# A change to a kernel

A Trainium2 kernel in Tile for eight cores. Each change is traced through the code before it is run; then its result is given, and at the end why.

## The inputs

From the reference program:

~~~python
D_MODEL = 1024
BATCH = 1
SEQ = 256
DEPTH = 2
GRID_W = 64
CTX_LEN = 256
HEAD_DIM = 64
N_HEADS = D_MODEL // 128
N_KV_HEADS = N_HEADS // 4
GQA_GROUP = N_HEADS // N_KV_HEADS
ATTN_WIDTH = N_HEADS * HEAD_DIM
KV_WIDTH = N_KV_HEADS * HEAD_DIM
WINDOW = 128
BLOCK = 128
ROPE_THETA = 10000.0
HYENA_ORDER = 2
HYENA_WIDTH = D_MODEL // 4
SHORT_CONV = 3
FILTER_BANDS = 16
FILTER_EMB = 2 * FILTER_BANDS + 1
FILTER_HIDDEN = 64
DECAY_TARGET = 1e-2
FAST_DECAY_PCT = 0.3
SLOW_DECAY_PCT = 1.5
FNET_WIDTH = D_MODEL // 4
FNET_GROUPS = 4
FNET_GROUP_DIM = FNET_WIDTH // FNET_GROUPS
N_BRANCHES = 3
Q_END = ATTN_WIDTH
K_END = Q_END + KV_WIDTH
V_END = K_END + KV_WIDTH
HY_END = V_END + (HYENA_ORDER + 1) * HYENA_WIDTH
FN_END = HY_END + FNET_WIDTH
IN_WIDTH = FN_END + N_BRANCHES * D_MODEL
D_FF = 256 * ((8 * D_MODEL // 3 + 255) // 256)
N_EXPERTS = 8
TOP_K = 2
EPS = 1e-6
kernel_name = "hybrid_dit_swa_hyena_fnet_moe"
~~~

The reference program's inputs, by name, type and shape, before any split over the cores:

~~~text
x: bfloat16 [1, 256, 1024]
c: bfloat16 [1, 1024]
ctx: bfloat16 [1, 256, 1024]
c_ctx: bfloat16 [1024]
w_ada: bfloat16 [2, 1024, 6144]
b_ada: bfloat16 [2, 6144]
norm1_g: bfloat16 [2, 1024]
norm2_g: bfloat16 [2, 1024]
w_in: bfloat16 [2, 1024, 4864]
q_norm_g: bfloat16 [2, 64]
k_norm_g: bfloat16 [2, 64]
attn_sink: bfloat16 [2, 8]
hy_conv_w: bfloat16 [2, 3, 1, 768]
hy_conv_b: bfloat16 [2, 768]
hy_filt_w1: bfloat16 [2, 33, 64]
hy_filt_b1: bfloat16 [2, 64]
hy_filt_freq1: bfloat16 [2, 64]
hy_filt_w2: bfloat16 [2, 64, 64]
hy_filt_b2: bfloat16 [2, 64]
hy_filt_freq2: bfloat16 [2, 64]
hy_filt_w3: bfloat16 [2, 64, 1024]
hy_bias: bfloat16 [2, 2, 256]
w_proj_attn: bfloat16 [2, 512, 1024]
w_proj_hyena: bfloat16 [2, 256, 1024]
w_proj_fnet: bfloat16 [2, 256, 1024]
w_out: bfloat16 [2, 1024, 1024]
ffn_w_gate: bfloat16 [1, 1024, 2816]
ffn_w_up: bfloat16 [1, 1024, 2816]
ffn_w_down: bfloat16 [1, 2816, 1024]
moe_router: bfloat16 [1, 1024, 8]
moe_w_gate: bfloat16 [1, 8, 1024, 2816]
moe_w_up: bfloat16 [1, 8, 1024, 2816]
moe_w_down: bfloat16 [1, 8, 2816, 1024]
~~~

## The kernel

This version passes the check below. Parts that the changes do not touch are left out, as marked.

~~~python
import math
import numpy as np
import concourse.bass as bass
from concourse import mybir
F32, F16, BF, I32 = mybir.dt.float32, mybir.dt.float16, mybir.dt.bfloat16, mybir.dt.int32
AF = mybir.ActivationFunctionType
ALU = mybir.AluOpType
AX = mybir.AxisListType
GROUPS = [list(range(8))]
D, L, FS, EPS = 1024, 256, 352, 1e-6
FCH = [(0, 128), (128, 128), (256, 96)]
FFS = 1.0 / 16.0
CAP = 96
NX = 80
FLIGHT = 4200
TWO_PI = 2.0 * math.pi
MAGIC = 1.5 * 2.0**23
def input_shard_spec():
    w = ("core_a", "core_b", "hbm")
    return {
        "x": (None, w, None),
        "ctx": (None, w, None),
# ... lines 23 to 50 left out
    def tp(m):
        return m.reshape(2, 128, -1).transpose(1, 0, 2)
# ... lines 53 to 89 left out
def kernel(tc, ins, outs):
# ... lines 91 to 100 left out
    with es:
        sb = es.enter_context(tc.sbuf_pool(name="sb", bufs=1))
        wpool = es.enter_context(tc.sbuf_pool(name="wp", bufs=1))
        mpool = es.enter_context(tc.sbuf_pool(name="mp", bufs=1))
        ps = es.enter_context(tc.psum_pool(name="ps", bufs=8))
        ET = mybir.EngineType
        es.enter_context(tc.manual_schedule(engines={ET.PE, ET.DVE, ET.Activation, ET.SP}))
        cnt = [0]
        def T(shape, dt, name, tag=None, bufs=None):
            cnt[0] += 1
            kw = {}
            if bufs:
                kw["bufs"] = bufs
            return sb.tile(shape, dt, name=f"{name}_{cnt[0]}", tag=tag or f"{name}_{cnt[0]}", **kw)
        def P(shape, dt=F32):
            cnt[0] += 1
            return ps.tile(shape, dt, name=f"ps_{cnt[0]}", tag="ps")
        def M(shape, dt, name, offset, bufs=1):
            cnt[0] += 1
            return mpool.tile(shape, dt, name=f"{name}_{cnt[0]}", tag=f"m_{name}", offset=offset, bufs=bufs)
        def W(shape, dt, name, offset):
            return wpool.tile(shape, dt, name=name, tag=name, offset=offset)
        V, A, G, PE = nc.vector, nc.scalar, nc.gpsimd, nc.tensor
        pid = nc.sync.partition_id()
        def bc(ap, shape):
            return ap.to_broadcast(shape)
        S, X = nc.sync, nc.scalar
# ... lines 128 to 133 left out
        S.dma_start(out=xs[0:32, :], in_=ins["x"][0])
        X.dma_start(out=identf[:], in_=id_d[:, :])
        S.dma_start(out=xs[32:64, :], in_=ins["ctx"][0])
        X.dma_start(out=cond[0:8, :], in_=ins["c"][0, :].rearrange("(k p) -> k p", p=128))
        X.dma_start(out=cond[8:16, :], in_=ins["c_ctx"][:].rearrange("(k p) -> k p", p=128))
        KB = 1024
# ... lines 140 to 143 left out
        S.dma_start(out=wa0[:], in_=ada[0, :, bass.ds(pid * 256, 256)].rearrange("(k p) c -> p k c", p=128))
# ... lines 145 to 148 left out
        S.dma_start(out=z66[:], in_=z66_d[:, :])
# ... lines 150 to 171 left out
        def hold(d, on):
            tc.add_manual_dep(d.ins, on.ins.name, mybir.DependencyInfo(mybir.DependencyClass.Sync, mybir.DependencyReason.DATA), reason="paced load")
        def bulk(dst, src, n=1, after=None):
            m = dst.shape[1] // n
            for i in range(n):
# ... lines 177 to 179 left out
                for e, sz in reversed(chain):
                    room -= sz
                    if room < 0:
                        if paced[0]:
                            hold(d, e)
                        break
                if after is not None:
                    hold(d, after)
                chain.append((d, size))
        def win_tile(l, offset):
            w = W([128, 8, 736], BF, f"win{l}", offset)
            src = ins["w_in"][l].rearrange("(k p) c -> p k c", p=128)
            def mixcols(after=None):
                for g in range(3):
                    bulk(w[:, :, 256 + 32 * g:288 + 32 * g], src[:, :, bass.ds(pid * 32 + (768 + 256 * g), 32)], after=after)
            def qkcols(after=None):
                bulk(w[:, :, 0:64], src[:, :, bass.ds(pid * 64, 64)], 1, after)
                bulk(w[:, :, 64:128], src[:, :, bass.ds((pid // 4) * 64 + 512, 64)])
                bulk(w[:, :, 128:192], src[:, :, bass.ds((pid // 4) * 64 + 640, 64)])
                bulk(w[:, :, 192:256], src[:, :, bass.ds((pid // 2) * 64 + 1536, 64)])
            def gatecols(after=None):
                bulk(w[:, :, 352:736], src[:, :, bass.ds(pid * 384 + 1792, 384)], 2, after=after)
            return w, mixcols, qkcols, gatecols
        win0, mixcols0, qkcols0, gatecols0 = win_tile(0, 24 * KB)
        S.dma_start(out=cwr[:], in_=ins["hy_conv_w"].rearrange("l j o (g c) -> (l j o) g c", g=3)[:, :, bass.ds(pid * 32, 32)])
        S.dma_start(out=cbrow[96:97].rearrange("p l (g c) -> p l g c", g=3), in_=ins["hy_conv_b"].rearrange("l (g c) -> l g c", g=3)[:, :, bass.ds(pid * 32, 32)].unsqueeze(0))
# ... lines 206 to 215 left out
        def proj_tile(l, offset):
            wp = W([128, 8, 1024], BF, f"wproj{l}", offset)
            wo = W([128, 8, 1024], BF, f"wout{l}", offset + 16 * KB)
            def load(after=None, late=None):
                bulk(wp[:, 4:6, :], ins["w_proj_hyena"][l].rearrange("(p b) c -> p b c", b=2), after=after)
                bulk(wp[:, 6:8, :], ins["w_proj_fnet"][l].rearrange("(p b) c -> p b c", b=2))
                bulk(wp[:, 0:4, :], ins["w_proj_attn"][l].rearrange("(p b) c -> p b c", b=4), 2)
                bulk(wo[:, 0:4], ins["w_out"][l].rearrange("(k p) c -> p k c", p=128)[:, 0:4], 2)
                bulk(wo[:, 4:8], ins["w_out"][l].rearrange("(k p) c -> p k c", p=128)[:, 4:8], 2, late)
            return wp, wo, load
        def load_wa1(after=None):
            bulk(wa1[:], ada[0, :, bass.ds(pid * 512 + 2048, 512)].rearrange("(k p) c -> p k c", p=128), 2, after)
        def load_wa2(after=None):
            bulk(wa2[:], ada[1, :, bass.ds(pid * 768, 768)].rearrange("(k p) c -> p k c", p=128), 4, after)
        fgu = W([128, 8, 2, FS], BF, "fgu", 68 * KB)
        fdn = W([128, 3, 1024], BF, "fdn", 80 * KB)
        def load_ffn(after=None):
            for q, n in enumerate(("ffn_w_gate", "ffn_w_up")):
                bulk(fgu[:, :, q, :], ins[n][0].rearrange("(k p) f -> p k f", p=128), 2, after)
            bulk(fdn[:, 0:2, :], ins["ffn_w_down"][0, 0:256].rearrange("(k p) c -> p k c", p=128))
            bulk(fdn[0:96, 2:3, :], ins["ffn_w_down"][0:1, 256:352].rearrange("o p c -> p o c"))
        wp0, wo0, load_proj0 = proj_tile(0, 36 * KB)
        win1, mixcols1, qkcols1, gatecols1 = win_tile(1, 92 * KB)
        def first_loads(after):
            hold(S.dma_start(out=w3[:], in_=ins["hy_filt_w3"].rearrange("l h (a c) -> (l h) a c", a=4)[:, :, bass.ds(pid * 32, 32)]), after)
            S.dma_start(out=core[:], in_=core_d[bass.ds(pid, 1)].rearrange("r p h f -> (r p) h f"))
            paced[0] = True
# ... lines 243 to 268 left out
        def rsqrt(dst, var, shape, tag):
            t_ = T(shape, F32, "nw" + tag, tag="nw" + tag, bufs=2)
            V.tensor_scalar(dst.bitcast(I32), var.bitcast(I32), -0.5, 1597463007.0, ALU.mult, ALU.add)
            for _ in range(2):
                V.tensor_tensor(t_[:], dst, dst, ALU.mult)
                V.scalar_tensor_tensor(t_[:], t_[:], -0.5, var, ALU.mult, ALU.mult)
                V.scalar_tensor_tensor(dst, t_[:], 1.5, dst, ALU.add, ALU.mult)
        RSQ = AF.Abs_reciprocal_sqrt
        def table(f):
            A.activation(wt[:], epsc[:], f)
        mods = T([128, 2, 6, 8, 2], F32, "mods")
        def ada_mm(dst, w, nch):
            p_ = P([128, nch, 4])
            for j in range(nch):
                for k in range(8):
                    PE.matmul(p_[:, j, :], w[:, k, 128 * j:128 * j + 128], cmov[:, k, :], start=(k == 0), stop=(k == 7))
            V.tensor_copy(dst, p_[:, :, 0:2])
            V.tensor_tensor(dst, p_[:, :, 2:4], dst, ALU.add)
        def xch(dst, src, pattern, kind, stream=None, sizes=None):
            ds, ss_ = (dst, src) if isinstance(dst, list) else ([dst], [src])
            kw = {"stream": stream} if stream else {}
            with tc.collective(replica_groups=GROUPS, shared_outs=ds, sems=1, **kw) as cc:
                (recv,) = cc.sems
                inc = 0
                for d_, s_ in zip(ds, ss_):
                    inc += cc.remote_dma_broadcast_einops(d_, s_, remote_sem=recv, sizes=sizes, **{kind: pattern})
                cc.wait_inc(recv, inc, acquire=ds)
        modA = T([128, 2, 2], F32, "modA")
        modAr = T([128, 8, 2, 2], F32, "modAr")
        def scale_vec(l, i):
            a = T([128, 2, 8], F32, "sv")
            g = vecT[:, 16 * i + 8 * l:16 * i + 8 * l + 8]
            V.scalar_tensor_tensor(a[:], mods[:, l, 3 * i + 1].rearrange("p k c -> p c k"), 1.0, bc(g.unsqueeze(1), [128, 2, 8]), ALU.add, ALU.mult)
            return a
        def ck(ap):
            return ap.rearrange("p c k t -> p (c k) t")
        def rms(x, nC):
            sq = T([128, nC, 8, 32], BF, "sq", tag="sq")
            sp = P([128, nC, 32])
            for hv in range(2):
                A.activation(sq[:, :, 4 * hv:4 * hv + 4], x[:, 0:nC, 4 * hv:4 * hv + 4], AF.Square)
                for k in range(4 * hv, 4 * hv + 4):
                    PE.matmul(sp[:], onesb[:], sq[:, :, k], start=(k == 0), stop=(k == 7))
            rstd = T([128, nC, 32], F32, "rstd", tag="rstd")
            A.activation(rstd[:], sp[:], RSQ, scale=1.0 / D, bias=epsc[:])
            return rstd
        h_i = [None, None]
        def shift_bc(l, i, nC):
            return bc(mods[:, l, 3 * i].rearrange("p k c -> p c k")[:, 0:nC].unsqueeze(3), [128, nC, 8, 32])
# ... lines 318 to 331 left out
        def warm(n, mov=None):
            pw = P([128, 512])
            for i in range(n):
                PE.matmul(pw[:], ident16[:], spec[:, 0:512] if mov is None else mov, start=True, stop=True)
# ... lines 336 to 371 left out
        def sin_stage(p_, s):
            t_ = T([128, 256], F32, "sn_t", tag="xa")
            V.tensor_scalar(t_[:], p_[:], fv[:, s:s + 1], fv[:, 2 + s:3 + s], ALU.mult, ALU.add)
            r_ = T([128, 256], F32, "sn_r", tag="xh")
            V.tensor_scalar(r_[:], t_[:], MAGIC, MAGIC, ALU.add, ALU.subtract)
            V.tensor_tensor(t_[:], t_[:], r_[:], ALU.subtract)
            o_ = T([128, 256], F32, "sn_o", tag="y1")
            A.activation(o_[:], t_[:], AF.Sin, scale=6.283185)
            return o_
# ... lines 381 to 399 left out
        hT = hT0
# ... lines 401 to 427 left out
        def spectra():
# ... lines 429 to 440 left out
            for l in range(2):
# ... lines 442 to 447 left out
                G.tensor_scalar(kb[:, 0:2], kb[:, 2:4], -1.0, None, ALU.mult)
                KA.append(ka)
                KBt.append(kb)
        def mods_rest(l, w, nch, m0):
            mb = T([128, nch, 2], F32, "modB")
            mr = T([128, 8, nch, 2], F32, "modBr")
            ada_mm(mb[:], w, nch)
            xch(mr[:], mb[:], "R p j c -> S p R j c", "repeat", stream="mod")
            def finish():
                V.tensor_tensor(mods[:, l, m0:].rearrange("p m k c -> p (m k) c").rearrange("p (r j) c -> p r j c", j=nch), mr[:],
                                bc(bT[:, l, m0:].rearrange("p m k -> p (m k)").rearrange("p (r j) -> p r j", j=nch).unsqueeze(3), [128, 8, nch, 2]), ALU.add)
            return finish
# ... lines 460 to 465 left out
        GC, GS, QG, SNK, HB, CD = [], [], [], [], [], []
        for l in range(2):
# ... lines 468 to 471 left out
            for hf in range(2):
# ... lines 473 to 476 left out
                for h in range(2):
                    G.tensor_tensor(sv[:, :, :, h], bc(rv[:, :, h].unsqueeze(1), [128, 2, 2, 16]), gv[:, :, :, 1 - h], ALU.mult)
            GC.append(gc)
            GS.append(gs)
            QG.append(g_)
            s_ = T([128, 2], F32, "snkf")
            G.tensor_copy(s_[:, 0:1], snk[:, l:l + 1])
            G.tensor_scalar(s_[:, 1:2], s_[:, 0:1], -1.0, None, ALU.mult)
            SNK.append(s_)
            cd = T([97, 3, 96], BF, "cd")
            G.memset(cd[96:97], 0.0)
            for j in range(3):
                V.tensor_scalar(cd[0:96, j], identf[0:96, 0:96], cwf[:, 3 * l + j:3 * l + j + 1], None, ALU.mult)
            G.tensor_copy(cd[96:97, 1], cbrow[96:97, l])
            CD.append(cd)
        def mixer(l, hT, win, wp, wo, xT, nC, after_half=None):
            t = 32 * nC
            n = 256 * nC
            q1 = 0 if nC == 2 else 1
            def mov(k):
                return hT[:, 0:nC, k]
# ... lines 498 to 529 left out
            for c in range(2):
                q0 = 0 if c < nC else 1
                hi = 256 if c < nC else 192
                p_ = P([128, 2, 256])
                for hf in range(2):
                    for k in range(8):
                        PE.matmul(p_[:, hf, 64 * q0:hi], hT[:, c, k, 128 * hf:128 * hf + 128], win[:, k, 64 * q0:hi], start=(k == 0), stop=(k == 7))
                qps.append(p_[:, :, 0:128].rearrange("p h (q d) -> p h q d", q=2))
                sqq = T([128, 2, 2, 64], F32, "sqq", tag="sqq", bufs=2)
                A.activation(sqq[:, :, q0:2], qps[c][:, :, q0:2], AF.Square)
                V.tensor_reduce(ss[:, c, :, q0:2], sqq[:, :, q0:2], AX.X, ALU.add)
                A.activation(v16[:, c, :, 0:hi - 128], p_[:, :, 128:hi], AF.Copy)
                qk_norm(c, q0)
            pc = P([128, 2 * nC, 96])
# ... lines 544 to 553 left out
            gps = {}
            def gates(b, lo=0, hi=8):
                if lo == 0:
                    gps[b] = P([128, n])
                for k in range(lo, hi):
                    PE.matmul(gps[b][:], win[:, k, 352 + 128 * b:480 + 128 * b], mov(k), start=(k == 0), stop=(k == 7))
                if hi == 8:
                    A.activation(gth[:, :, b].rearrange("p s (c t) -> p s c t", c=nC), gps[b][:].rearrange("p (c s t) -> p s c t", c=nC, t=32), AF.Tanh, scale=0.5)
            def hy_forward(o, z, z16):
                tb = T([128, nC, 2, 32], F32, "tb", tag="tb")
                G.tensor_tensor(tb[:].rearrange("p c h f -> p (c h) f"), z.rearrange("p c h f -> p (c h) f"), bc(HBf[l][:, o].unsqueeze(1), [128, 2 * nC, 32]), ALU.mult)
                pz = P([128, 4, nC, 32])
                for s, off in enumerate([0, 128, 256, 384]):
                    for hf in range(2):
                        PE.matmul(pz[:, s], dft[:, hf, off:off + 128], z16[:, :, hf, :], start=(hf == 0), stop=(hf == 1))
                return tb, pz
            def hy_spectrum(o, pz):
                kav = KA[l][:, :, 32 * o:32 * o + 32]
                kbv = KBt[l][:, :, 32 * o:32 * o + 32]
                y1 = T([128, 4, nC, 32], F32, "y1", tag="y1")
                y2 = T([128, 4, nC, 32], F32, "y2", tag="y2")
                V.tensor_tensor(y1[:], pz[:], bc(kav.unsqueeze(2), [128, 4, nC, 32]), ALU.mult)
                V.tensor_tensor(y2[:, 0:2], pz[:, 2:4], bc(kbv[:, 0:2].unsqueeze(2), [128, 2, nC, 32]), ALU.mult)
                V.tensor_tensor(y2[:, 2:4], pz[:, 0:2], bc(kbv[:, 2:4].unsqueeze(2), [128, 2, nC, 32]), ALU.mult)
                y16 = T([128, 4, nC, 32], F16, "y16", tag="y16")
                V.tensor_tensor(y16[:], y1[:], y2[:], ALU.add)
                return y16
            def hy_inverse(o, y16, tb, dst):
                pi = P([128, 2, nC, 32])
                for hf in range(2):
                    for s in range(4):
                        PE.matmul(pi[:, hf], idft[:, s, 128 * hf:128 * hf + 128], y16[:, s], start=(s == 0), stop=(s == 3))
                zn = T([128, nC, 2, 32], F32, "zn", tag="zn", bufs=2)
                V.tensor_tensor(zn[:], pi[:].rearrange("p h c f -> p c h f"), tb[:], ALU.add)
                V.tensor_tensor(dst, zn[:], uc[:, :, :, 32 * o:32 * o + 32], ALU.mult)
            def scores(c):
                nk = 512 if c == 0 else 256
                sps = []
                for hf in range(2):
                    s_ = P([128, nk])
                    PE.matmul(s_[:], qT[:, c, 128 * hf:128 * hf + 128], kTf[:, 512 - nk:512], start=True, stop=(c == 1))
                    if c == 0:
                        o_ = 128 * (1 - hf)
                        PE.matmul(s_[:, o_:o_ + 128], identb[:], maskb[:, hf], start=False, stop=True)
                    sps.append(s_)
                return sps
            def softmax(c, sps):
# ... lines 601 to 613 left out
            def normalise(c, pp, sm, es_):
                nk = 512 if c == 0 else 256
                V.tensor_tensor(sm[:], sm[:], es_[:], ALU.add)
                V.reciprocal(sm[:], sm[:])
                for hf in range(2):
                    V.tensor_scalar(pp[:, hf, 0:nk], pp[:, hf, 0:nk], sm[:, hf:hf + 1], None, ALU.mult)
            def flip(c, pp):
                nkc = 4 if c == 0 else 2
                pt = P([128, 2, nkc, 128], F16)
                for hf in range(2):
                    for kc in range(nkc):
                        PE.transpose(pt[:, hf, kc], pp[:, hf, 128 * kc:128 * kc + 128], ident16[:])
                pT = M([128, 2, 4, 128], F16, "pT", 16384, bufs=2)
                V.tensor_copy(pT[:, 0, 0:nkc], pt[:, 0])
                A.activation(pT[:, 1, 0:nkc], pt[:, 1], AF.Copy)
                return pT
            oT = P([64, 2, 256])
            def weigh(c, pT):
                nkc = 4 if c == 0 else 2
                for kc in range(nkc):
                    kg = kc + 4 - nkc
                    PE.matmul(oT[:, c].rearrange("p (h q) -> p h q", h=2), v16[:, kg // 2, kg % 2, 0:64], pT[:, :, kc], start=(kc == 0), stop=(kc == nkc - 1))
# ... lines 636 to 738 left out
        def gate_vec(l, i, c_):
            gt = T([128, 2, 8], F32, "gt")
            V.tensor_scalar(gt[:], mods[:, l, 3 * i + 2].rearrange("p k c -> p c k"), c_, None, ALU.mult)
            return gt
        def resid(xT, y, gt, nC):
            xn = T([128, nC, 8, 32], F32, "xn", tag="xn", bufs=2)
            gv = gt[:, 0:nC].rearrange("p c k -> p (c k)").unsqueeze(2)
            V.tensor_tensor(ck(xn[:]), ck(y[:]), bc(gv, [128, 8 * nC, 32]), ALU.mult)
            V.tensor_tensor(xn[:], xn[:], xT[:, 0:nC], ALU.add)
            return xn
        HBf = []
        for l in range(2):
            hb = T([128, 2, 32], F32, "hbf")
            G.tensor_copy(hb[:], hbias[:, l])
            HBf.append(hb)
        def reduce_tokens(send, nC):
            rc = T([128, 8, nC, 8, 32], F16, "rc", tag="hT")
            xch(rc[:].rearrange("p r c k t -> p r (c k t)"), send[:].rearrange("p s c k t -> p s (c k t)"), "R p S f -> S p R f", "rearrange")
            p_ = P([128, nC, 8, 32])
            for r in range(8):
                PE.matmul(p_[:].rearrange("p c k t -> p (c k t)"), ident16[:], rc[:, r].rearrange("p c k t -> p (c k t)"), start=(r == 0), stop=(r == 7))
            return p_
# ... lines 761 to 780 left out
        for hv in range(2):
# ... lines 782 to 791 left out
            xch(rc.rearrange("p r c k t -> p r (c k t)"), send[:].rearrange("p s c k t -> p s (c k t)"), "R p S f -> S p R f", "rearrange", stream=f"ff{hv}")
            rcs.append(rc)
        table(RSQ)
        gt2 = gate_vec(0, 1, 1.0 / FFS)
# ... lines 796 to 805 left out
        def load_egu(e):
            w = W([128, 8, 2, FS], BF, f"egu{e}", e * 11264)
            nc.sync.dma_start(out=w[:, :, 0, :], in_=ins["moe_w_gate"][0, e].rearrange("(k p) f -> p k f", p=128))
            nc.sync.dma_start(out=w[:, :, 1, :], in_=ins["moe_w_up"][0, e].rearrange("(k p) f -> p k f", p=128))
            egu[e] = w
        wp1, wo1, load_proj1 = proj_tile(1, 24 * KB)
        load_proj1()
        gu, wd = {}, {}
        GU_OFF = [0, 8, 16, 56, 68, 76, 84, 92, 24, 32, 40]
        WD_OFF = [64, 100, 48, 52, 0, 4, 8, 12, 16, 20, 56]
        ew = [ins[n][0, 0] for n in ("moe_w_gate", "moe_w_up", "moe_w_down")]
        def load_gu(i, off, sfx="", after=None):
            w = M([128, 8, 2, 256], BF, "gux", 4224) if sfx else W([128, 8, 2, 256], BF, f"gu{i}", off)
            for q in range(2):
                (S.dma_start if sfx else bulk)(w[:, :, q], ew[q][:, 256 * i:256 * i + 256].rearrange("(k p) f -> p k f", p=128), **({} if sfx else dict(after=after)))
            return w
        def load_wd(i, off, sfx="", after=None):
            w = M([128, 2, 1024], BF, "wdx", 12416) if sfx else W([128, 2, 1024], BF, f"wd{i}", off)
            (S.dma_start if sfx else bulk)(w[:], ew[2][256 * i:256 * i + 256].rearrange("(k p) c -> p k c", p=128), **({} if sfx else dict(after=after)))
            return w
        def half_gu(i, q, after=None):
            if i not in gu:
                gu[i] = W([128, 8, 2, 256], BF, f"gu{i}", GU_OFF[i] * KB)
            bulk(gu[i][:, :, q], ew[q][:, 256 * i:256 * i + 256].rearrange("(k p) f -> p k f", p=128), after=after)
        def get_gu(i, after=None):
            gu[i] = load_gu(i, GU_OFF[i] * KB, after=after)
        def get_wd(i, after=None):
            wd[i] = load_wd(i, WD_OFF[i] * KB, after=after)
        get_gu(0, fs_i)
        a11 = scale_vec(1, 0)
        hT3 = norm_mod(x2, 1, 0, 2, a11)
        get_gu(1, h_i[0])
        get_gu(2)
        get_gu(3)
        get_wd(0)
        get_gu(4)
        get_gu(5)
        a21 = scale_vec(1, 1)
        gt3 = gate_vec(1, 1, 0.5)
        shc = T([128, 8], F16, "shc")
        V.tensor_copy(shc[:], mods[:, 1, 3, :, 0])
        psr = P([8, 128], F16)
        PE.transpose(psr[:], shc[:], ident16[:])
        shr = T([8, 128], F16, "shr")
        A.activation(shr[:], psr[:], AF.Copy)
        pcr = P([32, 8])
        for k in range(8):
            PE.matmul(pcr[:], shc[:, k:k + 1].to_broadcast([128, 32]), rtr[:, k], start=(k == 0), stop=(k == 7))
        rtc = T([32, 8], F32, "rtc")
        V.tensor_copy(rtc[:], pcr[:])
        sq3 = T([128, 8, 32], BF, "sq3", tag="sq")
        xa3 = T([128, 8, 32], F16, "xa3", tag="h")
        def start_norm(hv, x):
            r = slice(4 * hv, 4 * hv + 4)
            A.activation(sq3[:, r], x[:, 0, r], AF.Square)
            V.tensor_tensor(xa3[:, r], x[:, 0, r], bc(a21[:, 0, r].unsqueeze(2), [128, 4, 32]), ALU.mult)
        x3 = mixer(1, hT3, win1, wp1, wo1, x2, 1, start_norm)
        hm = T([32, 1024], F16, "hm", tag="th", bufs=2)
        hall = T([128, 4096], F16, "hall", tag="hT")
        actx = hall[:, 2048:3808].rearrange("p (i n) -> p i n", i=22)
        hall = hall[:, 0:2048].rearrange("p (b f) -> p b f", b=2)
        ssp, plg = P([32, 1]), P([32, 8])
        pth = []
        def rows(q):
            pth.append(P([32, 4, 128], F16))
            for k in range(4):
                PE.transpose(pth[q][:, k], xa3[:, 4 * q + k], ident16[:])
        rows(0)
        for k in range(8):
            PE.matmul(ssp[:], sq3[:, k], onesb[:, 0:1], start=(k == 0), stop=(k == 7))
        for k in range(8):
            PE.matmul(plg[:], xa3[:, k], rtr[:, k], start=(k == 0), stop=(k == 7))
        rows(1)
        V.tensor_copy(hm[:, 0:512], pth[0][:].rearrange("p k d -> p (k d)"))
        rs3 = T([32, 1], F32, "rs3")
        A.activation(rs3[:], ssp[:], RSQ, scale=1.0 / D, bias=epsc[0:32])
        hm_i = A.activation(hm[:, 512:1024], pth[1][:].rearrange("p k d -> p (k d)"), AF.Copy)
        table(AF.Tanh)
        cmb = T([32, 8, 3], F32, "cmb")
        lg = T([32, 8], F32, "lg")
        V.scalar_tensor_tensor(lg[:], plg[:], rs3[:], rtc[:], ALU.mult, ALU.add)
        m8 = T([32, 8], F32, "m8")
        V.max(m8[:], lg[:])
        V.tensor_scalar(cmb[:, :, 0], lg[:], m8[:, 1:2], None, ALU.subtract)
        cm_i = V.scalar_tensor_tensor(cmb[:, :, 1], lg[:], m8[:, 0:1], cmb[:, :, 0], ALU.subtract, ALU.add)
        G.tensor_copy(cmb[:, :, 2], rs3[:].to_broadcast([32, 8]))
        cin = T([128, 2, 3], F32, "cin")
        xch(hall[:, :, 0:512], hm[:, 0:512], "R (a b) f -> S (R a) b f", "repeat", sizes={"b": 2}, stream="ha")
        xch(cin[:], cmb[:], "R (a b) S f -> S (R a) b f", "rearrange", sizes={"b": 2}, stream="cmb")
        xch(hall[:, :, 512:1024], hm[:, 512:1024], "R (a b) f -> S (R a) b f", "repeat", sizes={"b": 2}, stream="hb")
        half_gu(7, 1, hm_i)
        flight[0] = 2 * FLIGHT
        for i in range(8, 11):
            get_gu(i)
        for i in range(1, 11):
            get_wd(i)
        ovs = M([128, 2, 1024], F16, "ovs", 16512)
        G.memset(ovs[:], 0.0)
        gtrow = T([CAP, 512], F16, "gtrow", tag="v16")
        x3r = T([64, 2, 256], F32, "x3r", tag="xT")
        def shift_rows(n):
            ph = [P([128, 4, n]) for _ in range(2)]
            for q in range(2):
                PE.matmul(ph[q][:], shr[:], bc(ident16[0:8, 4 * q:4 * q + 4].unsqueeze(2), [8, 4, n]), start=True, stop=False)
            return ph
        def gather(ph, sel, hg):
            for q in range(2):
                for k in range(4):
                    for b in range(2):
                        PE.matmul(ph[q][:, k], hall[:, b, 512 * q + 128 * k:512 * q + 128 * k + 128], sel[:, b], start=False, stop=(k == 3 and b == 1))
                if q == 0:
                    V.tensor_copy(hg[:, 0:4], ph[q][:])
                else:
                    A.activation(hg[:, 4:8], ph[q][:], AF.Copy)
        px3 = P([64, 2, 256])
        def turn_x3(lo, hi):
            for k in range(lo, hi):
                q = (k // 2) % 2
                PE.transpose(px3[32 * q:32 * q + 32, k // 4, 128 * (k % 2):128 * (k % 2) + 128], x3[:, 0, k], identf[:])
        turn_x3(0, 2)
        ph = shift_rows(CAP)
        pgt = P([CAP, 512])
        for k in range(4):
            dg = T([128, 128], F16, "dg", tag="gcd", bufs=2)
            V.tensor_scalar(dg[:], identf[:], gt3[:, 0, k:k + 1], None, ALU.mult)
            PE.matmul(pgt[:, 128 * k:128 * k + 128], ones16[:, 0:CAP], dg[:], start=True, stop=True)
        mk = T([128, 3], F16, "mk")
        V.memset(mk[:, 0:1], 0.0)
        V.tensor_scalar(mk[:, 1:3], cin[:, :, 0], 0.0, None, ALU.is_ge)
        mr = T([128, 2], F32, "mr")
        V.scalar_tensor_tensor(mr[:], cin[:, :, 0], 0.0, cin[:, :, 2], ALU.is_ge, ALU.mult)
        ppos = P([128, 4])
        PE.matmul(ppos[:, 0:2], tri16, mk[:, 1:3], start=True, stop=False)
        PE.matmul(ppos[:, 0:2], ones16[:], mk[:, 0:2], start=False, stop=True)
        PE.matmul(ppos[:, 2:4], ones16[:], mk[:, 1:3], start=True, stop=True)
        turn_x3(2, 8)
        sel = T([128, 2, CAP], F16, "sel", tag="z16")
        for b in range(2):
            V.tensor_scalar(sel[:, b], iota[:, 0:CAP], ppos[:, b:b + 1], mr[:, b:b + 1], ALU.is_equal, ALU.mult)
        hg = T([128, 8, CAP], F16, "hg", tag="xh")
        gather(ph, sel, hg)
        pos = T([128, 4], F32, "pos")
        V.tensor_copy(pos[:], ppos[:])
        cw = T([128, 2], F32, "cw")
        A.activation(cw[:], cin[:, :, 1], AF.Tanh, scale=0.5)
        V.scalar_tensor_tensor(cw[:], cw[:], 1.0, mk[:, 1:3], ALU.add, ALU.mult)
        def weighted(p, n, tag):
            w = T([128, 2, n], F16, "selw", tag=tag)
            for b in range(2):
                V.tensor_scalar(w[:, b], iota[:, 0:n], p[:, b:b + 1], cw[:, b:b + 1], ALU.is_equal, ALU.mult)
            return w
        def turn(w, n, tag):
            pst = P([n, 256], F16)
            for b in range(2):
                PE.transpose(pst[:, 128 * b:128 * b + 128], w[:, b], ident16[:])
            r = T([n, 256], F16, "swT", tag=tag)
            A.activation(r[:], pst[:], AF.Copy)
            return r
        ntok = T([128, 1], F32, "ntok")
        V.tensor_tensor(ntok[:], pos[:, 2:3], pos[:, 3:4], ALU.add)
        nti = T([128, 1], I32, "nti")
        V.tensor_copy(nti[:], ntok[:])
        selw = weighted(pos, CAP, "zo")
        act = M([128, 22, CAP], F16, "acte", 0)
        def overflow():
            for q, lo in enumerate(range(CAP, 256, NX)):
                pos2 = T([128, 2], F32, f"pos2{q}")
                V.tensor_scalar(pos2[:], pos[:, 0:2], -float(lo), None, ALU.add)
                selx = T([128, 2, NX], F16, "selx", tag="tb")
                for b in range(2):
                    V.tensor_scalar(selx[:, b], iota[:, 0:NX], pos2[:, b:b + 1], mr[:, b:b + 1], ALU.is_equal, ALU.mult)
                swx = turn(weighted(pos2, NX, "rn"), NX, "fT")
                hgx = T([128, 8, NX], F16, "hgx", tag="uc")
                gather(shift_rows(NX), selx, hgx)
                for i in range(11):
                    w = load_gu(i, None, f"x{q}")
                    pgx = P([NX, 2, 256])
                    for k in range(8):
                        PE.matmul(pgx[:], hgx[:, k], w[:, k], start=(k == 0), stop=(k == 7))
                    tx = T([NX, 256], F32, "tx", tag="y1")
                    A.activation(tx[:], pgx[:, 0], AF.Tanh, scale=0.5)
                    V.scalar_tensor_tensor(tx[:], tx[:], 1.0, pgx[:, 0], ALU.add, ALU.mult)
                    ax = T([NX, 256], F16, "ax", tag="y16")
                    V.scalar_tensor_tensor(ax[:], tx[:], 0.5 * FFS, pgx[:, 1], ALU.mult, ALU.mult)
                    pax = P([128, 2, NX], F16)
                    for j in range(2):
                        PE.transpose(pax[:, j], ax[:, 128 * j:128 * j + 128], ident16[0:NX, 0:NX])
                    V.tensor_copy(actx[:, 2 * i:2 * i + 2], pax[:])
                pyx = [P([NX, 512]) for _ in range(2)]
                for i in range(11):
                    w = load_wd(i, None, f"x{q}")
                    for j in range(2):
                        for h in range(2):
                            PE.matmul(pyx[h][:], actx[:, 2 * i + j], w[:, j, 512 * h:512 * h + 512], start=(i + j == 0), stop=(i == 10 and j == 1))
                yx = T([NX, 1024], F16, "yx", tag="zz")
                for h in range(2):
                    V.tensor_copy(yx[:, 512 * h:512 * h + 512], pyx[h][:])
                pdx = P([128, 8, NX], F16)
                for k in range(8):
                    PE.transpose(pdx[:, k], yx[:, 128 * k:128 * k + 128], ident16[0:NX, 0:NX])
                dx = T([128, 8, NX], F16, "dx", tag="ff")
                V.tensor_tensor(dx[:], pdx[:], bc(gt3[:, 0].unsqueeze(2), [128, 8, NX]), ALU.mult)
                pbx = P([NX, 1024], F16)
                for k in range(8):
                    PE.transpose(pbx[:, 128 * k:128 * k + 128], dx[:, k], ident16[:])
                yx = T([NX, 1024], F16, "yx", tag="zz")
                V.tensor_copy(yx[:], pbx[:])
                for h in range(2):
                    for b in range(2):
                        p_ = P([128, 512])
                        PE.matmul(p_[:], swx[:, 128 * b:128 * b + 128], yx[:, 512 * h:512 * h + 512], start=True, stop=True)
                        dst = ovs[:, b, 512 * h:512 * h + 512]
                        V.tensor_tensor(dst, p_[:], dst, ALU.add)
        for i in range(11):
            w = gu[i]
            pp_ = P([128, 2, 2, CAP])
            for j in range(2):
                for q in range(2):
                    for k in range(8):
                        PE.matmul(pp_[:, q, j], w[:, k, q, 128 * j:128 * j + 128], hg[:, k], start=(k == 0), stop=(k == 7))
            th = T([128, 2, CAP], F32, "the", tag="sqq", bufs=2)
            A.activation(th[:], pp_[:, 0], AF.Tanh, scale=0.5)
            V.scalar_tensor_tensor(th[:], th[:], 1.0, pp_[:, 0], ALU.add, ALU.mult)
            V.scalar_tensor_tensor(act[:, 2 * i:2 * i + 2], th[:], 0.5 * FFS, pp_[:, 1], ALU.mult, ALU.mult)
            if i == 0:
                swT = turn(selw, CAP, "uT")
                V.tensor_copy(x3r[:], px3[:])
                A.activation(gtrow[:], pgt[:], AF.Copy)
        yd = T([128, 4, CAP], F16, "yd", tag="y1")
        ye = T([CAP, 1024], F16, "ye", tag="xa")
        psx = {}
        ya = [T([CAP, 512], F16, f"ya{j}", tag=["oF", "oA"][j]) for j in range(2)]
        def down_rows(j, lo, hi):
            py0 = P([CAP, 512])
            for i in range(lo, hi):
                PE.matmul(py0[:], act[:, i], wd[i // 2][:, i % 2, 0:512], start=(i == lo), stop=(i == hi - 1))
            V.tensor_tensor(ya[j][:], py0[:], gtrow[:], ALU.mult)
        down_rows(0, 0, 16)
        cnt_reg = nc.values_load(nti[0:1, 0:1], min_val=0, max_val=256)
        with tc.If(cnt_reg > CAP):
            overflow()
        pt = P([CAP, 512], F16)
        pd = {}
        def down(dc, lo=0, hi=22):
            if lo == 0:
                pd[dc] = P([128, CAP])
            p_ = pd[dc]
            for i in range(lo, hi):
                PE.matmul(p_[:], wd[i // 2][:, i % 2, 128 * dc:128 * dc + 128], act[:, i], start=(i == 0), stop=(i == 21))
            if hi < 22:
                return
            if dc % 2:
                V.tensor_scalar(yd[:, dc - 4], p_[:], gt3[:, 0, dc:dc + 1], None, ALU.mult)
            else:
                A.activation(yd[:, dc - 4], p_[:], AF.Copy, scale=gt3[:, 0, dc:dc + 1])
        down(4, 0, 16)
        down(5, 0, 16)
        down_rows(1, 16, 22)
        V.tensor_tensor(ye[:, 0:512], ya[0][:], ya[1][:], ALU.add)
        def flip_rows(lo, hi):
            for c in range(lo, hi):
                PE.transpose(pt[:, 128 * c:128 * c + 128], yd[:, c], ident16[:])
            V.tensor_copy(ye[:, 512 + 128 * lo:512 + 128 * hi], pt[:, 128 * lo:128 * hi])
        def add_overflow(h):
            psx[h] = [P([128, 512]) for _ in range(2)]
            for b in range(2):
                PE.matmul(psx[h][b][:], ident16[:], ovs[:, b, 512 * h:512 * h + 512], start=True, stop=False)
        rc = T([128, 2, 2, 512], F16, "rc", tag="hT")
        def scatter(h):
            send = M([128, 2, 512], F16, f"send{h}", 4224 + 2048 * h)
            for b in range(2):
                PE.matmul(psx[h][b][:], swT[:, 128 * b:128 * b + 128], ye[:, 512 * h:512 * h + 512], start=False, stop=True)
            V.tensor_copy(send[:, 0], psx[h][0][:])
            A.activation(send[:, 1], psx[h][1][:], AF.Copy)
            xch(rc[:, h], send[:], "R (S a) b f -> S (R a) b f", "rearrange", sizes={"a": 16}, stream=f"s{h}")
        og = W([64, 8, 2, 256], BF, "og", 84 * KB)
        def finish(h):
            pf = P([64, 256])
            for i in range(4):
                q, b = i // 2, i % 2
                z0 = 33 - 32 * q - b
                PE.matmul(pf[:], zsel[:, z0:z0 + 64], rc[:, h, b, 256 * q:256 * q + 256], start=(i == 0), stop=(i == 3))
            ob = T([64, 256], BF, f"ob{h}", tag=["oH", "qT"][h])
            V.tensor_tensor(ob[:], pf[:], x3r[:, h], ALU.add)
            xch(og[:, :, h], ob[:], "R p f -> S p R f", "repeat", stream=f"o{h}")
        down(4, 16)
        add_overflow(0)
        down(5, 16)
        scatter(0)
        down(6)
        add_overflow(1)
        flip_rows(0, 2)
        down(7)
        flip_rows(2, 4)
        scatter(1)
        for h in range(2):
            finish(h)
        ov = out[0].rearrange("(r t) (h q f) -> h q t r f", t=32, h=2, q=2)
        for h in range(2):
            for q in range(2):
                [S, X][q].dma_start(out=ov[h, q], in_=og[32 * q:32 * q + 32, :, h])
~~~

## The check

Each version is built for the chip and then run in the instruction-level simulator with its race detector on. The run must end, and the outputs must be finite and agree with the reference within bounds. A version can fail by a data race, a semaphore race, a deadlock, NaN or inf, wrong values, a read of memory that it has not written, or a refusal by the build. The simulator fills memory that was never written with NaN and refuses most reads of bytes that still belong to an earlier tile. Tile gives a tile its slot at its first write; tiles of one tag take their slots in the order in which the code first writes them, while other ready work may be reordered; a deadlock over slots is found when the kernel is built.

## Change 1, to the kernel above

~~~diff
--- before.py
+++ after.py
@@ -1040,7 +1040,7 @@
             for i in range(lo, hi):
                 PE.matmul(py0[:], act[:, i], wd[i // 2][:, i % 2, 0:512], start=(i == lo), stop=(i == hi - 1))
             V.tensor_tensor(ya[j][:], py0[:], gtrow[:], ALU.mult)
-        down_rows(0, 0, 16)
+        down_rows(0, 0, 18)
         cnt_reg = nc.values_load(nti[0:1, 0:1], min_val=0, max_val=256)
         with tc.If(cnt_reg > CAP):
             overflow()
@@ -1058,9 +1058,9 @@
                 V.tensor_scalar(yd[:, dc - 4], p_[:], gt3[:, 0, dc:dc + 1], None, ALU.mult)
             else:
                 A.activation(yd[:, dc - 4], p_[:], AF.Copy, scale=gt3[:, 0, dc:dc + 1])
-        down(4, 0, 16)
-        down(5, 0, 16)
-        down_rows(1, 16, 22)
+        down(4, 0, 18)
+        down(5, 0, 18)
+        down_rows(1, 18, 22)
         V.tensor_tensor(ye[:, 0:512], ya[0][:], ya[1][:], ALU.add)
         def flip_rows(lo, hi):
             for c in range(lo, hi):
@@ -1078,6 +1078,7 @@
             V.tensor_copy(send[:, 0], psx[h][0][:])
             A.activation(send[:, 1], psx[h][1][:], AF.Copy)
             xch(rc[:, h], send[:], "R (S a) b f -> S (R a) b f", "rearrange", sizes={"a": 16}, stream=f"s{h}")
+        ob_i = []
         og = W([64, 8, 2, 256], BF, "og", 84 * KB)
         def finish(h):
             pf = P([64, 256])
@@ -1086,11 +1087,11 @@
                 z0 = 33 - 32 * q - b
                 PE.matmul(pf[:], zsel[:, z0:z0 + 64], rc[:, h, b, 256 * q:256 * q + 256], start=(i == 0), stop=(i == 3))
             ob = T([64, 256], BF, f"ob{h}", tag=["oH", "qT"][h])
-            V.tensor_tensor(ob[:], pf[:], x3r[:, h], ALU.add)
+            ob_i.append(V.tensor_tensor(ob[:], pf[:], x3r[:, h], ALU.add))
             xch(og[:, :, h], ob[:], "R p f -> S p R f", "repeat", stream=f"o{h}")
-        down(4, 16)
+        down(4, 18)
         add_overflow(0)
-        down(5, 16)
+        down(5, 18)
         scatter(0)
         down(6)
         add_overflow(1)
@@ -1103,4 +1104,4 @@
         ov = out[0].rearrange("(r t) (h q f) -> h q t r f", t=32, h=2, q=2)
         for h in range(2):
             for q in range(2):
-                [S, X][q].dma_start(out=ov[h, q], in_=og[32 * q:32 * q + 32, :, h])
+                hold([S, X][q].dma_start(out=ov[h, q], in_=og[32 * q:32 * q + 32, :, h]), ob_i[1])
~~~

### Trace

1. The diff, hunk by hunk.
 - `down_rows(0, 0, 16)` becomes `down_rows(0, 0, 18)`: PSUM tile `py0`, `act[:, 0..17]`, `wd[0..8]`, result in `ya[0]`.
 - `down(4, 0, 16)`, `down(5, 0, 16)` and `down_rows(1, 16, 22)` become bounds 18: tiles `pd[4]`, `pd[5]`, a second `py0`, `ya[1]`.
 - `ob_i = []` is a new Python list.
 - In `finish`, the handle of the DVE add into `ob` is appended to `ob_i`.
 - `down(4, 16)` and `down(5, 16)` become `down(4, 18)` and `down(5, 18)`.
 - The four output DMAs on S and X are wrapped in `hold(..., ob_i[1])`, a Sync edge each.

2. Do the two halves of the row product still cover 22 chunks exactly once? The first call runs i=0..17: i=0 has `start=(i == lo)` true, i=9 has neither flag, i=17 has `stop=(i == hi - 1)`. The second call runs i=18 (start), 19, 20, 21 (stop). 18 + 4 = 22, with no gap or repeat. `wd[i // 2][:, i % 2, ...]` reaches `wd[8]` row 1 at i=17 and `wd[9]` row 0 at i=18, then `wd[10]` row 1 at i=21. All eleven exist. Each partial is scaled by `gtrow`, and `ye[:, 0:512]` adds both, so the sum is unchanged apart from fp16 rounding of a different partition of it.

3. Do the column products survive? `down(4, 0, 18)` allocates `pd[4]` because lo is 0, runs i=0 with start and i=1..17 without flags, and returns since 18 < 22. `down(4, 18)` skips the allocation, runs 18..21, with stop at 21, then evacuates by `A.activation`, dc being even. `down(5, ...)` is the same and evacuates on DVE. A leftover 16 in one call would double count; both resumptions carry 18. Arithmetic closes.

4. Could an open group in `pd[4]` be cleared by another start in its bank? The groups open together are `pd[4]`, `pd[5]`, the second `py0`, and `psx[0]`. The Trainium skill's PSUM page says a starting matmul clears the bits over its whole bank and quadrants. Every `P` call makes its own tile under tag "ps" with `bufs=8`, and a tile is padded to one bank, so no two live ones share a bank. The order of first writes is unchanged: `py0`, the overflow tiles, `pd[4]`, `pd[5]`, second `py0`, `psx[0]` twice, and so on.

5. Are eight slots still enough? `pt` is first written in `flip_rows(0, 2)`, so before that the live set is `pd[4]`, `pd[5]`, `py0`, then two `psx[0]`. After `scatter(0)` the set is `pd[6]` and `psx[1]` twice besides releases, then `pt`, `pd[7]`. Even with no release among `pd[4]`, `pd[5]`, `psx[0]` (2), `pd[6]`, `psx[1]` (2) and `pt` the total is 8, and `py0` is released by the DVE multiply issued before them. The change moves no allocation. No slot cycle arises.

6. Is `act[:, 16]` and `act[:, 17]` written before the earlier reads? The expert loop writes `act[:, 2 * i:2 * i + 2]`; i=8 writes chunks 16 and 17, and the whole loop to i=10 stands above `down_rows(0, 0, 18)`. Tile derives the PE wait on that DVE write. Closed.

7. Is `wd[8]` loaded, and can its load depend on something now behind PE? `get_wd(i)` for 1..10 stands well above the loop. `WD_OFF[8]` is 16, a 4 KiB tile (2 x 1024 x 2 bytes) at 16..20 KiB. That overlaps `gu[2]` at 16..24 KiB, whose last readers are the i=2 matmuls, ahead of `down_rows` in PE order. So the load becomes free before PE reaches i=16. Its pacing in `bulk` is partly left out, but the printed holds name only earlier loads or `after`, none of them the changed matmuls. The loads stand before the `If`, so moving the wait on `wd[8]` in front of the branch puts PE behind a load already in the queue, not behind one inside the block.

8. Does the overflow branch touch what the longer prefix uses? `overflow()` loads into "gux" at 4224..12416 and "wdx" at 12416..16512 in `mpool`, and writes `ovs`, `actx` and work tags. `act` ends at 22 x 96 x 2 = 4224 bytes, so it meets none of these. `ya[0]` uses tag "oF", which no printed line of the branch takes, and the `pd` tiles are opened after it. Not disturbed.

9. Are the new handles of the right kind? `hold` uses `d.ins` and `on.ins.name`. `bulk` is given `after=hm_i`, an `A.activation` handle, and holds the load on it; here a DVE handle takes that place. For the `d` side, `first_loads` passes `S.dma_start(...)` directly. `X.dma_start` is the same call on the other queue. `ob_i` has two entries when the last loop runs, since `for h in range(2): finish(h)` precedes it, so index 1 is valid. `finish` closes over `ob_i`, which is defined before the calls.

10. Can the Sync edges form a cycle? The output DMA for h=0 now waits for the second `ob` add. That add needs `pf` of `finish(1)`, thus `rc[:, 1]` received from `scatter(1)` on all cores, and `x3r`. All of that, and the broadcasts, is written above the output DMAs. Nothing upstream of the add reads `out` or waits for an output DMA, on this core or on a peer. S and X hold back only the final stores, with no later instruction behind them. No cycle.

11. Does the edge replace the wait that makes `og` valid? The store reads `og[..., h]`, written by remote DMA; the order comes from `cc.wait_inc(recv, inc, acquire=ds)` in `xch`. The hold is an additional edge onto a different producer, the DVE add of this core, and removes no tracked dependency. The second `ob` add finishing says nothing about arrivals from peers, but the acquire still stands for each `og[:, :, h]`. No race and no unwritten read follows.

12. Weighing: the bounds are consistent in all five calls, and the extra edges only delay the last stores. The riskiest new access is the read of `wd[8]` and `act[:, 16:18]` by the first row group, closed by `get_wd(i)` over 1..10 and the expert loop both standing ahead of it. No fault was found; the version is expected to pass, with small residual doubt about left-out lines of `bulk`.

Verdict before the run: it passes the check (chance of passing: 95 in 100).

### Result

The version passed the check.

## Why change 1 passed

A near version deadlocked:

~~~text
concourse.bass_interp.DeadlockException: Deadlock detected!
Tile rc_532_3177 (needed by I-3195, InstRemoteDMABroadcastHostgenTriggerAnt from kernel.py::290) is waiting for a slot of tag 'hT' of pool 'sb' (bufs=1); all of that tag's slots are held by hall_297_1768.
Tile ps_363_2417 (needed by I-2408, BassTileConditionalBlock from kernel.py::1060) is waiting for a slot of tag 'ps' of pool 'ps' (bufs=8); only 2 of that tag's slots are held (by ps_357_2348, ps_358_2361), but this control-flow block can't start until as many are free as its body uses.
If the tiles on a line above must be live at the same time, raise bufs= for their tag or give some of them another tag.
[cut]
~~~

From that version to this one:

~~~diff
--- before.py
+++ after.py
@@ -1036,4 +1036,14 @@
         psx = {}
         ya = [T([CAP, 512], F16, f"ya{j}", tag=["oF", "oA"][j]) for j in range(2)]
+        def down_rows(j, lo, hi):
+            py0 = P([CAP, 512])
+            for i in range(lo, hi):
+                PE.matmul(py0[:], act[:, i], wd[i // 2][:, i % 2, 0:512], start=(i == lo), stop=(i == hi - 1))
+            V.tensor_tensor(ya[j][:], py0[:], gtrow[:], ALU.mult)
+        down_rows(0, 0, 18)
+        cnt_reg = nc.values_load(nti[0:1, 0:1], min_val=0, max_val=256)
+        with tc.If(cnt_reg > CAP):
+            overflow()
+        pt = P([CAP, 512], F16)
         pd = {}
         def down(dc, lo=0, hi=22):
@@ -1049,20 +1059,8 @@
             else:
                 A.activation(yd[:, dc - 4], p_[:], AF.Copy, scale=gt3[:, 0, dc:dc + 1])
-        def down_rows(j, lo, hi):
-            py0 = P([CAP, 512])
-            for i in range(lo, hi):
-                PE.matmul(py0[:], act[:, i], wd[i // 2][:, i % 2, 0:512], start=(i == lo), stop=(i == hi - 1))
-            V.tensor_tensor(ya[j][:], py0[:], gtrow[:], ALU.mult)
-        down(4, 0, 12)
-        down(5, 0, 12)
-        down_rows(0, 0, 18)
-        cnt_reg = nc.values_load(nti[0:1, 0:1], min_val=0, max_val=256)
-        with tc.If(cnt_reg > CAP):
-            overflow()
-        down(4, 12, 20)
-        down(5, 12, 20)
+        down(4, 0, 18)
+        down(5, 0, 18)
         down_rows(1, 18, 22)
         V.tensor_tensor(ye[:, 0:512], ya[0][:], ya[1][:], ALU.add)
-        pt = P([CAP, 512], F16)
         def flip_rows(lo, hi):
             for c in range(lo, hi):
@@ -1092,7 +1090,7 @@
             ob_i.append(V.tensor_tensor(ob[:], pf[:], x3r[:, h], ALU.add))
             xch(og[:, :, h], ob[:], "R p f -> S p R f", "repeat", stream=f"o{h}")
-        down(4, 20)
+        down(4, 18)
         add_overflow(0)
-        down(5, 20)
+        down(5, 18)
         scatter(0)
         down(6)
~~~

The easiest place to break is the conditional block around `overflow()`. The rule comes from the message: a control-flow block "can't start until as many are free as its body uses", counted in slots of tag "ps" (bufs=8).

In the near version `down(4, 0, 12)` and `down(5, 0, 12)` ran before `with tc.If(cnt_reg > CAP)` and resumed after it. Two slots were held (ps_357_2348 and ps_358_2361), which left six free. They are `pd[4]` and `pd[5]`: the counter `cnt[0]` runs on from them through `py0`, `pos2`, `selx` and `selw` to ps_363, the first PSUM tile of the block. The block waited for more than six. The matmuls that finish both sums, and the evacuations that release them, came after the block, so the wait closed on itself. The other printed line likely follows: `rc` needs the "hT" slot of `hall`, and `hall` is still read in `overflow()` by `gather`, and through `actx`.

Here the only partial sum that the down stage opens before the block is `py0` of `down_rows(0, 0, 18)`. It is closed by `stop=(i == hi - 1)` and read out by `V.tensor_tensor(ya[j][:], py0[:], gtrow[:], ALU.mult)` before the `If`. `px3` and `pgt` are copied out at `i == 0`. `down(4, 0, 18)` and `down(5, 0, 18)` stand after the block. Moving 16 to 18 lengthens the first part of each split sum and shortens the rest, without carrying one across it.

On a chip. No chip run of this version is shown, and a pass in the simulator leaves that open.

The trace in hindsight. Step 8 came closest, with "the `pd` tiles are opened after it", but used this only to exclude disturbance; no step asked how many slots the block itself must find free. Step 5 is incomplete: its eight tiles leave out `pd[7]`, which would be the ninth, so a release is needed; `pd[4]`'s `A.activation` and `pd[5]`'s `V.tensor_scalar` are written earlier and provide two. Its `py0` remark also fits only the first `py0`: the multiply that releases the second is written after `pd[4]` and `pd[5]` are opened, though before `psx[0]`. Step 4's list of groups open together is wrong: `psx[0]` opens only after the second `py0` and `pd[4]` have stopped, and `psx[1]`, open together with `pd[7]`, is missing; its conclusion stands, since each tile has its own bank. Step 12 miscounts: six calls carry the new bound, not five. The other recounts hold: 18 + 4 = 22 chunks, `act` 4224 bytes, "gux" to 12416, "wdx" to 16512, `wd[8]` at 16 to 20 KiB inside `gu[2]`. Step 7 rested partly on left-out lines of `bulk`; the pass settles that doubt for the build and simulator only.

To carry over. When partial sums are split around a `tc.If` under `manual_schedule`, count the PSUM slots still held at the block against what its body needs, and, where too few are free, check that enough of the held slots are released by work written before the block.
